# A change to a kernel

A Trainium2 kernel in Tile. Each change is traced through the code before it is run; then its result is given, and at the end why.

## The inputs

From the reference program:

~~~python
D_MODEL = 4096
BATCH = 1
SEQ = 256
DEPTH = 1
PLE_DIM = 256
HEAD_DIM = 128
D_MIX = D_MODEL
D_GDN = D_MIX // 2
D_ATT = D_MIX - D_GDN
GDN_V_HEADS = D_GDN // HEAD_DIM
GDN_K_HEADS = GDN_V_HEADS // 2
GDN_KEY_DIM = GDN_K_HEADS * HEAD_DIM
CONV_WIDTH = 5
CONV_DIM = 2 * GDN_KEY_DIM + D_GDN
GDN_CHUNK = 64
ATT_HEADS = D_ATT // HEAD_DIM
DILATED_PATTERNS = ((128, 1), (512, 4), (2048, 16))
ROPE_THETA = 10000.0
LN_EPS = 1e-5
RMS_EPS = 1e-6
NEG_INF = -1e30
SPLITS = (GDN_KEY_DIM, GDN_KEY_DIM, D_GDN, D_GDN, 2 * GDN_V_HEADS, 2 * GDN_V_HEADS,
          D_ATT, D_ATT, D_ATT, D_ATT)
N_IN = sum(SPLITS)
SPLIT_POINTS = tuple(int(c) for c in np.cumsum(SPLITS)[:-1])
kernel_name = 'hybrid_gdn_dilated_attention_encoder_layer'
_first_inputs = setup_inputs
_narrow_inputs = setup_inputs
~~~

The reference program's inputs, by name, type and shape:

~~~text
x: float32 [1, 256, 4096]
p: float32 [1, 1, 256, 256]
w_in: float32 [1, 4096, 14400]
conv_w: float32 [1, 5, 4096]
a_log: float32 [1, 2, 16]
dt_bias: float32 [1, 2, 16]
gdn_norm_w: float32 [1, 128]
w_out: float32 [1, 4096, 4096]
ln1_g: float32 [1, 4096]
ln1_b: float32 [1, 4096]
w_ple_gate: float32 [1, 4096, 4096]
w_ple_up: float32 [1, 256, 4096]
ln2_g: float32 [1, 4096]
ln2_b: float32 [1, 4096]
~~~

## The kernel

This version passes the check below. Parts that the changes do not touch are left out, as marked.

~~~python
from contextlib import ExitStack
import numpy as np
import concourse.bass as bass
import concourse.tile as tile
from concourse import mybir
F32 = mybir.dt.float32
F32R = mybir.dt.float32r
I32 = mybir.dt.int32
AF = mybir.ActivationFunctionType
ALU = mybir.AluOpType
AX = mybir.AxisListType
PSUM = bass.MemoryType.PSUM
P = 128
SEQ = 256
D = 4096
KT = D // P
NC = 512
KC = 2
NCH = KT // KC
NPAIR = 4
ALPHA = float(2.0 ** 0.25)
ISQ = float(128.0 ** -0.5)
L2_EPS = 1e-6
RMS_EPS = 1e-6
LN_EPS = 1e-5
PACE = 1.1
ZB = 1
def _const_layout():
    off, o = {}, 0
    for name, n in (
        ("ident", 128), ("m1", 256), ("m2", 256), ("lnc", 512), ("cos", 256), ("sin", 256),
        ("up32", 32), ("i32", 32), ("quad", 4), ("one", 2),
    ):
        off[name] = (o, n)
        o += n
    return off, o
COFF, CLEN = _const_layout()
def _constants():
# ... lines 39 to 58 left out
    c["one"] = np.ones((P, 2))
    return np.ascontiguousarray(np.concatenate([np.asarray(c[n], np.float32) for n in COFF], 1))
class Kernel:
    def __init__(self, tc, a, out):
        self.tc, self.nc, self.a, self.out = tc, tc.nc, a, out
        self.fg, self.bg = [], []
    def mmul(self, out, **kw):
        self.tc.keep_in_program_order(self.nc.tensor.matmul(out, **kw))
    def trans(self, out, in_, ident):
        self.tc.keep_in_program_order(self.nc.tensor.transpose(out, in_, ident))
    def slot(self):
        for q in (self.fg, self.bg):
            if not q:
                continue
            q[0][1] -= 1
            while q and q[0][1] <= 0:
                try:
                    q[0][1] = next(q[0][0])
                except StopIteration:
                    q.pop(0)
            if self.fg:
                break
    def later(self, gen, q=None):
        (self.bg if q is None else q).append([gen, 1])
    def drain(self):
        while self.bg or self.fg:
            self.slot()
    def prep(self, place=None):
        if not self.wq:
            return
        src, shape = self.wq.pop(0)
        nc = self.nc
        raw = self.wp.tile([P, KC * NC], F32, tag="raw", name="raw", bufs=3)
        nc.sync.dma_start(raw, src)
        if place is None:
            wh = self.wp.tile([P, KC * NC], F32R, tag="wh", name="wh", bufs=3)
            wl = self.wp.tile([P, KC * NC], F32R, tag="wl", name="wl", bufs=3)
        else:
            wh = self.xp.tile([P, KC * NC], F32R, tag=f"xh{place}", name="wh")
            wl = self.xp.tile([P, KC * NC], F32R, tag=f"xl{place}", name="wl")
        nc.scalar.copy(wh, raw)
        nc.vector.tensor_tensor(wl, raw, wh.bitcast(F32), op=ALU.subtract)
        m = shape[1]
        self.ready.append((wh.rearrange("p (k n) -> p k n", n=m), wl.rearrange("p (k n) -> p k n", n=m)))
    def chunk(self):
        while len(self.ready) < 3 and self.wq:
            self.prep()
        return self.ready.pop(0)
    def mm(self, accs, w, lhs, kts, first, last, ts=(0, 1), n=slice(0, NC)):
        wh, wl = w
        for j, kt in enumerate(kts):
            for t in ts:
                h, l = lhs(kt, t)
                s = first and j == 0
                e = last and j == len(kts) - 1
                self.mmul(accs[t][:, n], lhsT=h, rhs=wh[:, j, n], start=s, stop=False)
                self.mmul(accs[t][:, n], lhsT=h, rhs=wl[:, j, n], start=False, stop=False)
                self.mmul(accs[t][:, n], lhsT=l, rhs=wh[:, j, n], start=False, stop=e)
            self.slot()
    def group(self, lhs, accs=None, chunks=range(NCH), first=True, last=True, hook=None):
        accs = accs or self.accs()
        chunks = list(chunks)
        for c in chunks:
            self.mm(accs, self.chunk(), lhs, [2 * c, 2 * c + 1],
                    first and c == chunks[0], last and c == chunks[-1])
            if hook:
                hook(c)
        return accs
    def accs(self):
        return [self.pa.tile([P, NC], F32, tag="acc", name="acc") for _ in range(2)]
    def ps(self, *dims):
        t = self.pm.tile([P, NC], F32, tag="mx", name="mx")
        if len(dims) == 2:
            return t.rearrange("p (a b) -> p a b", b=dims[1])[:, :dims[0]]
        if len(dims) == 3:
            return t.rearrange("p (a b c) -> p a b c", b=dims[1], c=dims[2])[:, :dims[0]]
        return t
    def split(self, h, l, src):
        self.nc.scalar.copy(h, src)
        self.nc.vector.tensor_tensor(l, src, h.bitcast(F32), op=ALU.subtract)
    def rsqrt(self, x, n, pool, name="rs"):
        nc = self.nc
        tile = lambda k, dt=F32: pool.tile([P, n], dt, tag=name + k, name=name + k, bufs=2)
        hi, y0, t, t2, y1, r = tile("i", I32), tile("y", I32), tile("t"), tile("u"), tile("f"), tile("r")
        V = nc.vector
        V.tensor_scalar(hi, x.bitcast(I32), 1, None, op0=ALU.logical_shift_right)
        V.tensor_scalar(y0, hi, -1.0, float(0x5F3759DF), op0=ALU.mult, op1=ALU.add)
        y = y0.bitcast(F32)
        V.tensor_tensor(t, y, y, op=ALU.mult)
        V.scalar_tensor_tensor(t, t, -0.1875, x, op0=ALU.mult, op1=ALU.mult)
        V.scalar_tensor_tensor(y1, t, 0.5625, y, op0=ALU.add, op1=ALU.mult)
        V.tensor_tensor(t2, y1, y1, op=ALU.mult)
        V.scalar_tensor_tensor(t2, t2, 64.0 / 9, x, op0=ALU.mult, op1=ALU.mult)
        V.scalar_tensor_tensor(t, t2, -10.0 / 3, t2, op0=ALU.add, op1=ALU.mult)
        V.scalar_tensor_tensor(r, t, 5.0, y1, op0=ALU.add, op1=ALU.mult)
        return r
    def cst(self, name, *dims):
        o, n = COFF[name]
        t = self.consts[:, o:o + n]
        if len(dims) == 2:
            return t.rearrange("p (a b) -> p a b", b=dims[1])
        if len(dims) == 3:
            return t.rearrange("p (a b c) -> p a b c", b=dims[1], c=dims[2])
        return t
    def gates(self, acc):
        nc, cp, sp = self.nc, self.cp, self.mp
        tmp = sp.tile([P, 512], F32, tag="th", name="g_tmp", bufs=2)
        ab = tmp[:, 0:128].rearrange("p (a b) -> p a b", a=2)
        abT = sp.tile([64, SEQ], F32, tag="th", name="abT", bufs=2)
# ... lines 168 to 177 left out
        self.g = cp.tile([P, 2, 2, 16], F32, name="g")
        self.beta = cp.tile([P, 2, 2, 16], F32, name="beta")
        g2 = self.g.rearrange("p t d h -> p t (d h)")
        b2 = self.beta.rearrange("p t d h -> p t (d h)")
        V = nc.vector
        nc.scalar.activation(na, vec[:, 32:64], AF.Exp)
        V.tensor_tensor(w[0], ab[:, :, 0:32], vec[:, 0:32].unsqueeze(1).to_broadcast([P, 2, 32]), op=ALU.add)
        V.scalar_tensor_tensor(w[1], w[0], -1.0, w[0], op0=ALU.mult, op1=ALU.max)
        nc.scalar.activation(w[1], w[1], AF.Exp, scale=-1.0)
        V.tensor_scalar(w[2], w[1], 2.0, None, op0=ALU.add)
        V.reciprocal(w[2], w[2])
        V.tensor_tensor(w[1], w[1], w[2], op=ALU.mult)
        V.tensor_tensor(w[2], w[1], w[1], op=ALU.mult)
        V.tensor_scalar(w[3], w[2], 1.0 / 17, 1.0 / 15, op0=ALU.mult, op1=ALU.add)
        for k in (13, 11, 9, 7, 5, 3, 1):
            if k % 4 == 1:
                yield 1
            V.tensor_tensor(w[3], w[3], w[2], op=ALU.mult)
            V.tensor_scalar(w[3], w[3], 1.0 / k, None, op0=ALU.add)
        V.scalar_tensor_tensor(w[3], w[1], 2.0, w[3], op0=ALU.mult, op1=ALU.mult)
        V.scalar_tensor_tensor(w[3], w[0], 0.0, w[3], op0=ALU.max, op1=ALU.add)
        V.scalar_tensor_tensor(g2, w[3], -1.0, na.unsqueeze(1).to_broadcast([P, 2, 32]), op0=ALU.mult, op1=ALU.mult)
        V.tensor_scalar(w[0], ab[:, :, 32:64], -1.0, 80.0, op0=ALU.mult, op1=ALU.min)
        nc.scalar.activation(w[0], w[0], AF.Exp)
        V.tensor_scalar(w[0], w[0], 1.0, None, op0=ALU.add)
        V.reciprocal(b2, w[0])
        self.gh = cp.tile([P, 2, 2, 16], F32R, name="gh")
        self.gl = cp.tile([P, 2, 2, 16], F32R, name="gl")
        self.split(self.gh, self.gl, self.g)
        self.m1r = cp.tile([P, 2, P], F32R, name="m1r")
# ... lines 208 to 211 left out
        for d in range(2):
            a, b = d, 1 - d
            self.mmul(pe[:, d], lhsT=m2[:, d], rhs=self.g[:, b, d], start=True, stop=True)
            self.mmul(pe[:, 2 + d], lhsT=m1[:, d], rhs=self.g[:, a, d], start=True, stop=True)
        self.E = cp.tile([P, 4, 16], F32, name="E")
        self.nEd = cp.tile([P, 2, 16], F32, name="nEd")
# ... lines 218 to 220 left out
    def conv_silu(self, nat, base, i, dst):
# ... lines 222 to 227 left out
        cv = mp.tile([P, 2, SEQ], F32, tag="cv", name="cv", bufs=1)
        ws = [self.convw[:, base + i + c] for c in range(2)]
        for c in range(2):
            nc.scalar.activation(cv[:, c], ps[:, c], AF.Copy, scale=ws[c][:, 2:3])
        for j in (0, 1, 3, 4):
            s = j - 2
            lo, hi = max(0, -s), SEQ - max(0, s)
            for c in range(2):
                nc.vector.scalar_tensor_tensor(
                    cv[:, c, lo:hi], ps[:, c, lo + s:hi + s], ws[c][:, j:j + 1], cv[:, c, lo:hi], op0=ALU.mult, op1=ALU.add)
            yield 1
        th = mp.tile([P, 2, SEQ], F32, tag="th", name="th", bufs=2)
# ... lines 240 to 242 left out
    def gdn_kq(self, st, p, nat):
        nc, mp = self.nc, self.mp
        st.kqT = mp.tile([P, 2, 2, SEQ], F32, tag="kqT", name="kqT", bufs=1)
        for kh in range(2):
            yield from self.conv_silu(nat, p * 8, 2 * kh, st.kqT[:, kh])
        sq = mp.tile([P, 8, P], F32, tag="Q", name="sq", bufs=2)
# ... lines 249 to 254 left out
        S = mp.tile([P, 8], F32, tag="st_S", name="st_S", bufs=2)
# ... lines 256 to 258 left out
        st.vsc = mp.tile([P, 2, 2, 2], F32, tag="st_v", name="st_v", bufs=2)
        nc.vector.scalar_tensor_tensor(st.vsc.rearrange("p a b c -> p (a b c)"), S, 0.5, rs, op0=ALU.mult, op1=ALU.mult)
        r2 = mp.tile([P, 2, 2, 2], F32, tag="st_r2", name="st_r2", bufs=2)
        nc.vector.tensor_tensor(r2.rearrange("p a b c -> p (a b c)"), rs, rs, op=ALU.mult)
        st.rq = mp.tile([P, 2, 2, 2], F32, tag="st_q", name="st_q", bufs=2)
        nc.vector.tensor_scalar(st.rq.rearrange("p a b c -> p (a b c)"), rs, ISQ, None, op0=ALU.mult)
        st.c = mp.tile([P, 2, 2, 4], F32, tag="st_c", name="st_c", bufs=2)
# ... lines 266 to 270 left out
        st.ce = mp.tile([P, 2, 4], F32, tag="st_ce", name="st_ce", bufs=2)
# ... lines 272 to 274 left out
    def gdn_v(self, st, p, nat):
        nc, mp = self.nc, self.mp
        ident = self.cst("ident")
        st.V = mp.tile([P, 2, 4, P], F32, tag="V", name="V", bufs=1)
        for kh in range(2):
            vT = mp.tile([P, 2, SEQ], F32, tag="kqm", name="vT", bufs=2)
# ... lines 281 to 288 left out
    def delta(self, st, p, os_):
        nc, mp = self.nc, self.mp
        m2 = self.cst("m2", 2, P)
        KH = range(2)
# ... lines 293 to 296 left out
        for kh in KH:
            kq = st.kqT[:, kh]
            kx = mp.tile([P, 6, P], F32, tag="kx", name="kx", bufs=2)
            kd.append(kx[:, 0:2])
            ko.append(kx[:, 2:6].rearrange("p (j a) c -> p j a c", a=2))
            kqm.append(mp.tile([P, 2, 2, P], F32, tag="kqm", name="kqm", bufs=2))
# ... lines 303 to 311 left out
        for kh in KH:
            for d in range(2):
                G = mp.tile([P, 2, 2, 2, P], F32R, tag=("X", "Y")[d], name="G", bufs=2)
# ... lines 315 to 321 left out
        F, B, Q = [], [], []
        for kh in KH:
            fb = mp.tile([P, 2, 4, P], F32, tag="fb", name="fb", bufs=2)
# ... lines 325 to 335 left out
        b32 = mp.tile([P, 2, 4, 32], F32, tag="b32", name="b32", bufs=1)
        bs = mp.tile([P, 2, 8, 32], F32, tag="bs", name="bs", bufs=1)
        z = mp.tile([P, 2, 8, 32], F32, tag="z", name="z", bufs=1)
        r = mp.tile([P, 2, 8, 32], F32, tag="r", name="r", bufs=1)
        cr = mp.tile([P, 2, 8, 32], F32, tag="cr", name="cr", bufs=1)
# ... lines 341 to 357 left out
        fill = []
        for kh in KH:
            Q.append(mp.tile([P, 2, 4, P], F32, tag="Q", name="Q", bufs=2))
# ... lines 361 to 377 left out
        X = [mp.tile([P, 4, 2, P], F32, tag="X", name="X", bufs=2) for kh in KH]
        Y = [mp.tile([P, 4, 2, P], F32, tag="Y", name="Y", bufs=2) for kh in KH]
# ... lines 380 to 392 left out
        def runs(x, i):
            v = x[:, i]
            return bass.AP(tensor=v.tensor, offset=v.offset, ap=[list(v.ap[0]), [64, 2], [160, 2], [1, 32]])
        halves = lambda x, i: x[:, i].rearrange("p d (a c) -> p (d a) c", a=2)[:, 0:4:3]
        sub = lambda x, n: x.rearrange("p (a b c) -> p a b c", b=2, c=32) if n == 32 else x.rearrange("p (a c) -> p a c", a=2)
        for n, pick in ((32, runs), (64, halves)):
            S = []
            for kh in KH:
# ... lines 401 to 403 left out
                S.append(mp.tile([P, 4, P], F32, tag="S", name="S", bufs=2))
# ... lines 405 to 426 left out
        DH = [(d, h) for d in range(2) for h in range(2)]
        wa, us = [], []
        for kh in KH:
# ... lines 430 to 432 left out
            wu = mp.tile([P, 2, 2, 2, P], F32, tag="X", name="wu", bufs=2)
# ... lines 434 to 442 left out
        for kh in KH:
# ... lines 444 to 448 left out
            vb.append(mp.tile([P, 2, 2, P], F32, tag="S", name="vb", bufs=2))
# ... lines 450 to 457 left out
        for kh in KH:
# ... lines 459 to 461 left out
            wb.append(mp.tile([P, 2, 2, P], F32, tag="kqm", name="wb", bufs=2))
# ... lines 463 to 474 left out
    def gdn_rest(self, st, p):
        nc, mp = self.nc, self.mp
        ident = self.cst("ident")
        ms = mp.tile([P, 2, 2, 2], F32, tag="ms", name="ms", bufs=2)
        os_ = [mp.tile([P, 2, 2, P], F32, tag=f"o{kh}", name="o", bufs=1) for kh in range(2)]
        yield from self.delta(st, p, os_)
        for kh in range(2):
            sq = mp.tile([P, P], F32, tag="sqo", name="sqo", bufs=2)
# ... lines 483 to 486 left out
        t1 = mp.tile([P, 2, 2, 2], F32, tag="f_t", name="f_t", bufs=1)
        f = mp.tile([P, 2, 2, 2], F32, tag="f_f", name="f_f", bufs=1)
# ... lines 489 to 497 left out
        yt = mp.tile([P, 4, SEQ], F32, tag="yt", name="yt", bufs=1)
# ... lines 499 to 516 left out
    def keep(self, i, yt):
        if i % 4 < 3:
            self.nc.sync.dma_start(self.yd[i], yt.rearrange("p a b -> p (a b)"))
        else:
            self.ylast[i] = yt
    def zgate(self, accs, zs):
        nc = self.nc
        for t in range(2):
            th = self.mp.tile([P, 2 * SEQ], F32, tag="th", name="thz", bufs=2)
            nc.scalar.activation(th, accs[t], AF.Tanh, scale=0.5)
            nc.vector.scalar_tensor_tensor(zs[:, t], th, 1.0, accs[t], op0=ALU.add, op1=ALU.mult)
            yield 1
    def rope(self, accs, dst):
        nc = self.nc
        cos, sin = self.cst("cos", 2, P), self.cst("sin", 2, 2, 64)
        for t in range(2):
            x = accs[t].rearrange("p (h d) -> p h d", d=P)
            d = dst[:, t].rearrange("p (h d) -> p h d", d=P)
            tmp = self.mp.tile([P, 4, P], F32, tag="th", name="rtmp", bufs=2)
            nc.vector.tensor_tensor(d, x, cos[:, t].unsqueeze(1).to_broadcast([P, 4, P]), op=ALU.mult)
            for k in range(2):
                nc.vector.tensor_tensor(
                    tmp[:, :, k * 64:(k + 1) * 64], x[:, :, (1 - k) * 64:(2 - k) * 64],
                    sin[:, t, k].unsqueeze(1).to_broadcast([P, 4, 64]), op=ALU.mult)
            nc.vector.tensor_tensor(d, d, tmp, op=ALU.add)
            yield 2
    def att_T(self, st, nat, name, scale):
        nc = self.nc
        ident = self.cst("ident")
        dst = self.mp.tile([P, 4, SEQ], F32, tag="fb", name=name + "T", bufs=2)
        for hp in range(2):
            ps = self.ps(2, SEQ)
            for c in range(2):
                for t in range(2):
                    h = 2 * hp + c
                    self.trans(ps[:, c, t * P:(t + 1) * P], nat[:, t, h * P:(h + 1) * P], ident)
            nc.scalar.mul(dst[:, 2 * hp:2 * hp + 2], ps, scale)
            yield 1
        setattr(st, name, dst)
    def att_scores(self, st):
# ... lines 557 to 559 left out
        st.pt = []
        st.den = mp.tile([P, 4, 2], F32, tag="den", name="den", bufs=2)
        def scores(h):
            ps = self.ps(2, SEQ)
            for t in range(2):
                self.mmul(ps[:, t], lhsT=st.q[:, h, t * P:(t + 1) * P], rhs=st.k[:, h], start=True, stop=True)
            sm = mp.tile([P, 2, SEQ], F32, tag="S", name="sm", bufs=2)
            nm = mp.tile([P, 2], F32, tag="nm", name="nm", bufs=2)
            nc.vector.tensor_tensor(sm, ps, lnc, op=ALU.add)
            nc.vector.tensor_reduce(nm, sm, axis=AX.X, op=ALU.max, negate=True)
            for t in range(2):
                nc.scalar.activation(sm[:, t], sm[:, t], AF.Exp, bias=nm[:, t:t + 1], accum_out=st.den[:, h, t:t + 1])
            return sm
        sms = []
        for h in range(5):
            if h < 4:
                sms.append(scores(h))
                yield 2
            if h:
# ... lines 579 to 582 left out
                if h % 2:
                    pp = mp.tile([P, 2, 2, SEQ], F32, tag="X", name="pT", bufs=2)
                nc.scalar.copy(pp[:, 1 - h % 2], pt)
                st.pt.append(pp[:, 1 - h % 2])
                yield 1
    def att_av(self, st, b):
# ... lines 589 to 591 left out
        rd = mp.tile([P, 4, 2], F32, tag="rd", name="rd", bufs=2)
        nc.vector.reciprocal(rd, st.den)
        yt = mp.tile([P, 4, SEQ], F32, tag="nat", name="yt", bufs=2)
        for hp in range(2):
# ... lines 596 to 603 left out
            yn = mp.tile([P, 2, 2, P], F32, tag="kqm", name="yn", bufs=2)
# ... lines 605 to 611 left out
            for c in range(2):
                for t in range(2):
                    self.trans(pt[:, c, t * P:(t + 1) * P], yn[:, c, t], ident)
            nc.scalar.mul(yt[:, 2 * hp:2 * hp + 2], pt, 0.5)
            yield 1
        self.keep(4 + b, yt)
    def build(self):
        nc, tc, a = self.nc, self.tc, self.a
        with ExitStack() as ctx:
            self.cp = ctx.enter_context(tc.tile_pool(name="cp", bufs=1))
            self.xp = ctx.enter_context(tc.tile_pool(name="xp", bufs=1))
            dp = ctx.enter_context(tc.tile_pool(name="dp", bufs=1, space=bass.MemoryType.DRAM))
            self.yd = {i: dp.tile([P, 4 * SEQ], F32, name=f"yd{i}") for i in (0, 1, 2, 4, 5, 6)}
            self.ylast = {}
            self.wp = ctx.enter_context(tc.tile_pool(name="wp", bufs=1))
            self.pa = ctx.enter_context(tc.tile_pool(name="pa", bufs=4, space=PSUM))
            self.pm = ctx.enter_context(tc.tile_pool(name="pm", bufs=4, space=PSUM))
            with tc.tile_pool(name="mp", bufs=1) as self.mp:
                self.mixer()
            with tc.tile_pool(name="lp", bufs=1) as self.lp:
                self.tail()
    def xtiles(self):
        h, l = {}, {}
        def new(i):
            h[i] = self.xp.tile([P, 4, SEQ], F32R, tag=f"xh{i}", name=f"xh{i}")
            l[i] = self.xp.tile([P, 4, SEQ], F32R, tag=f"xl{i}", name=f"xl{i}")
        lhs = lambda kt, t: (h[kt // 4][:, kt % 4, t * P:(t + 1) * P], l[kt // 4][:, kt % 4, t * P:(t + 1) * P])
        return h, l, lhs, new
    def mixer(self):
        nc, a = self.nc, self.a
        self.ready = []
        big = lambda name, g, cs=range(NCH): [(a[name][g, c], (KC, NC)) for c in cs]
        self.wq = big("w1", 0) + [(a["wab"][i], (16, 64)) for i in range(2)]
        for g in range(1, 28):
            self.wq += big("w1", g)
        parts = ([0, 1, 2, 3, 4, 5, 8, 9, 10, 11, 12, 13], [6, 7, 14, 15])
        for cs in parts:
            for g in range(2):
                self.wq += big("w2", g, cs)
        for g in range(2, 8):
            self.wq += big("w2", g)
        self.wq += [(a["wup"][g], (KC, NC)) for g in range(4)]
        for g in range(8):
            self.wq += big("w3", g)
            if g < 4:
                self.wq.append((a["wup"][4 + g], (KC, NC)))
        xh, xl, lhs, new = self.xtiles()
        accs = self.accs()
        self.consts = self.cp.tile([P, CLEN], F32, name="consts")
        self.convw = self.cp.tile([P, 32, 5], F32, name="convw")
        self.normw = self.cp.tile([P, 1], F32, name="normw")
        self.lnT = self.cp.tile([P, 2, KT], F32, name="lnT")
        def load_x(i):
            raw = self.mp.tile([P, 2, SEQ], F32, tag="nat", name="xraw", bufs=2)
            nc.sync.dma_start(raw, a["xT"][i])
            if i % 2 == 0:
                new(i // 2)
            r = slice(2 * (i % 2), 2 * (i % 2) + 2)
            self.split(xh[i // 2][:, r], xl[i // 2][:, r], raw)
        for i in range(NCH):
            load_x(i)
            self.prep()
            if i:
                self.mm(accs, self.ready.pop(0), lhs, [2 * i - 2, 2 * i - 1], i == 1, False)
            if i == 8:
                nc.sync.dma_start(self.consts, a["consts"])
                nc.sync.dma_start(self.convw, a["convw"])
                nc.sync.dma_start(self.normw, a["normw"])
                nc.sync.dma_start(self.lnT, a["lnT"])
        self.mm(accs, self.chunk(), lhs, [2 * NCH - 2, 2 * NCH - 1], False, True)
        yh, yl, self.lhs_y, newy = self.xtiles()
        def ysplit(c):
            if c % 2 == 0 and c // 2 - 1 in (0, 1, 2, 4, 5, 6):
                i = c // 2 - 1
                raw = self.wp.tile([P, 4, SEQ], F32, tag="raw", name="yraw", bufs=3)
                nc.sync.dma_start(raw.rearrange("p a b -> p (a b)"), self.yd[i])
                newy(i)
                self.split(yh[i], yl[i], raw)
        class St:
            pass
        for b in range(4):
            st, sa = St(), St()
            for part in range(7):
                if b or part:
                    accs = self.group(lhs, hook=ysplit if (b, part) == (3, 6) else None)
                if part < 2:
                    nat = self.mp.tile([P, 2, NC], F32, tag="nat", name="nat", bufs=2)
                    for t in range(2):
                        nc.scalar.copy(nat[:, t], accs[t])
                    if b == 0 and part == 0:
                        gacc = self.ps()[0:64, 0:SEQ]
                        for c in range(2):
                            wh, wl = self.chunk()
                            for j in range(16):
                                kt = 16 * c + j
                                h, l = xh[kt // 4][:, kt % 4], xl[kt // 4][:, kt % 4]
                                for k, (w, x) in enumerate(((wh, h), (wl, h), (wh, l))):
                                    self.mmul(gacc, lhsT=w[:, j], rhs=x, start=kt + k == 0, stop=kt + k == KT + 1)
                        self.later(self.gates(gacc))
# ... lines 711 to 713 left out
                elif part < 4:
                    nat = self.mp.tile([P, 2, NC], F32, tag="nat", name="nat", bufs=2)
                    self.later(self.rope(accs, nat), self.fg)
                    self.later(self.att_T(sa, nat, "qk"[part - 2], ISQ if part == 2 else 1.0))
                elif part == 4:
                    sa.v = self.mp.tile([P, 2, NC], F32, tag="va", name="va", bufs=1)
# ... lines 720 to 722 left out
                else:
                    zs = self.mp.tile([P, 2, NC], F32, tag="zs", name="zs", bufs=ZB)
                    self.later(self.zgate(accs, zs), self.fg)
                    (st if part == 5 else sa).zs = zs
            self.later(self.att_av(sa, b))
        self.oacc = [self.accs(), self.accs()]
        for g in range(2):
            self.group(self.lhs_y, self.oacc[g], parts[0], True, False)
        self.drain()
        for i in (3, 7):
            newy(i)
            self.split(yh[i], yl[i], self.ylast[i])
    def tail(self):
        nc, a, lp = self.nc, self.a, self.lp
        ident = self.cst("ident")
        y = lp.tile([P, 2, 8, NC], F32, name="y")
        pT = lp.tile([P, 2, SEQ], F32, name="pT_")
        ph = lp.tile([P, 2, SEQ], F32R, name="ph")
        pl = lp.tile([P, 2, SEQ], F32R, name="pl")
        nc.sync.dma_start(pT, a["pT"])
        self.split(ph, pl, pT)
        st1, st2 = ([lp.tile([P, 8, 6], F32, name=f"st{i}_{t}") for t in range(2)] for i in range(2))
        lhs_p = lambda kt, t: (ph[:, kt, t * P:(t + 1) * P], pl[:, kt, t * P:(t + 1) * P])
        ple = []
        def embed():
            g = len(ple)
            accs = [self.ps(), self.ps()]
            self.mm(accs, self.chunk(), lhs_p, [0, 1], True, True)
            pe = lp.tile([P, 2, NC], F32, tag=f"ple{g % 4}", name="ple")
            for t in range(2):
                nc.scalar.mul(pe[:, t], accs[t], 0.5)
            ple.append(pe)
        rows = lp.tile([5, 8, NC], F32R, name="rows")
        sel = lp.tile([5, 2], F32, name="sel")
        nc.sync.dma_start(sel, a["sel"])
        n5 = lp.tile([P, 2, 5], F32R, name="n5")
        for t in range(2):
            nc.scalar.copy(n5[:, t, 3:5], self.cst("one"))
        def mk_rows(g):
            r5 = lp.tile([5, NC], F32, tag="xs", name="r5", bufs=5)
            nc.sync.dma_start(r5, a["rows"][:, g * NC:(g + 1) * NC])
            rh = lp.tile([5, NC], F32R, tag="rh", name="rh", bufs=1)
            rl = lp.tile([5, NC], F32, tag="rl", name="rl", bufs=1)
            nc.scalar.copy(rh, r5)
            nc.vector.tensor_tensor(rl, r5, rh.bitcast(F32), op=ALU.subtract)
            nc.vector.tensor_scalar(rl, rl, sel[:, 0:1], None, op0=ALU.mult)
            nc.vector.scalar_tensor_tensor(rows[:, g], rh.bitcast(F32), sel[:, 1:2], rl, op0=ALU.mult, op1=ALU.add)
        rest = range(NCH - 3, NCH)
        for g in range(8):
            xs = []
            for t in range(2):
                x = lp.tile([P, NC], F32, tag="xs", name="xs", bufs=5)
                nc.sync.dma_start(x, a["x"][t * P:(t + 1) * P, g * NC:(g + 1) * NC])
                xs.append(x)
            def fin(t):
                nc.vector.scalar_tensor_tensor(y[:, t, g], xs[t], ALPHA, accs[t], op0=ALU.mult, op1=ALU.add)
                nc.vector.bn_stats(st1[t][:, g], y[:, t, g])
            if g < 7:
                if g < 2:
                    accs = self.group(self.lhs_y, self.oacc[g], [6, 7, 14, 15], False, True)
                else:
                    accs = self.group(self.lhs_y)
                fin(0)
                fin(1)
                continue
            accs = self.group(self.lhs_y, None, range(NCH - 3), True, False)
            while len(self.ready) < 3:
                self.prep()
            ws = [self.ready.pop(0) for _ in rest]
            norms = []
            for t in range(2):
                for w, c in zip(ws, rest):
                    self.mm(accs, w, self.lhs_y, [2 * c, 2 * c + 1], False, c == NCH - 1, ts=(t,))
                    if t:
                        self.prep()
                fin(t)
                norms.append(self.ln_stats(st1[t], f"l1{t}"))
        hh, hl, lhs, newh = self.xtiles()
        for i in range(8):
            newh(i)
        def norm(g, ts=(0, 1)):
            for t in ts:
                rstd, nmr = norms[t]
                nc.scalar.activation(y[:, t, g], y[:, t, g], AF.Identity, scale=rstd, bias=nmr)
        def norm_T(g):
            for k2 in range(2):
                ps = self.ps(2, SEQ)
                for c in range(2):
                    for t in range(2):
                        j = 2 * k2 + c
                        self.trans(ps[:, c, t * P:(t + 1) * P], y[:, t, g, j * P:(j + 1) * P], ident)
                for c in range(2):
                    j = 2 * k2 + c
                    kt = 4 * g + j
                    gs, bs = self.lnT[:, 0, kt:kt + 1], self.lnT[:, 1, kt:kt + 1]
                    ht = lp.tile([P, NC], F32, tag="th2", name="ht", bufs=4)[:, 0:SEQ]
                    nc.vector.tensor_scalar(ht, ps[:, c], gs, bs, op0=ALU.mult, op1=ALU.add)
                    self.split(hh[g][:, j], hl[g][:, j], ht)
        norm(0)
        embed()
        embed()
        embed()
        norm_T(0)
        norm(1)
        embed()
        norm_T(1)
        norm(2)
        R = 6
        for g in range(8):
            gb = []
            for i in range(3):
                r = lp.tile([P, NC], F32, tag="xs", name=f"gb{i}", bufs=5)
                nc.sync.dma_start(r, a["lnr"][i:i + 1, g * NC:(g + 1) * NC].to_broadcast([P, NC]))
                gb.append(r)
            def resid(t):
                nc.gpsimd.tensor_tensor(y[:, t, g], y[:, t, g], gb[0], op=ALU.mult)
                nc.gpsimd.tensor_tensor(y[:, t, g], y[:, t, g], gb[1], op=ALU.add)
            def fin(t, n=slice(0, NC), st=None):
                th = lp.tile([P, NC], F32, tag="th2", name="th2", bufs=4)[:, n]
                yy = y[:, t, g, n]
                nc.scalar.activation(th, accs[t][:, n], AF.Tanh, scale=0.5)
                nc.vector.scalar_tensor_tensor(th, th, 1.0, ple[g][:, t, n], op0=ALU.add, op1=ALU.mult)
                nc.vector.scalar_tensor_tensor(yy, yy, ALPHA, th, op0=ALU.mult, op1=ALU.add)
                nc.vector.bn_stats(st2[t][:, g] if st is None else st, yy)
            accs = self.accs()
            if g < 7:
                for c in range(NCH):
                    if g == 0 and c % 2 == 0 and 2 + c // 2 < 8:
                        norm_T(2 + c // 2)
                        if 3 + c // 2 < 8:
                            norm(3 + c // 2)
                    self.mm(accs, self.chunk(), lhs, [2 * c, 2 * c + 1], c == 0, c == NCH - 1)
                for t in range(2):
                    resid(t)
                    fin(t)
                if g < 4:
                    embed()
                mk_rows(g)
                for t in range(2):
                    nc.vector.tensor_tensor(y[:, t, g], y[:, t, g], gb[2], op=ALU.mult)
        mk_rows(7)
        for t in range(2):
            resid(t)
        halves = [slice(i * SEQ, (i + 1) * SEQ) for i in range(2)]
        acc1 = [accs[1], self.accs()[0]]
        for c in range(NCH - R):
            w = self.chunk()
            self.mm(accs, w, lhs, [2 * c, 2 * c + 1], c == 0, False, ts=(0,))
            for i in range(2):
                self.mm([None, acc1[i]], w, lhs, [2 * c, 2 * c + 1], c == 0, False, ts=(1,), n=halves[i])
        for i in range(R - len(self.ready)):
            self.prep(None if len(self.ready) < 3 else i)
        rest = range(NCH - R, NCH)
        ws = [self.ready.pop(0) for _ in rest]
        zmul = lambda t: nc.gpsimd.tensor_tensor(y[:, t, 7], y[:, t, 7], gb[2], op=ALU.mult)
        for w, c in zip(ws, rest):
            self.mm(accs, w, lhs, [2 * c, 2 * c + 1], False, c == NCH - 1, ts=(0,))
        fin(0)
        st7 = lp.tile([P, 9, 6], F32, name="st7")
        nc.vector.tensor_copy(st7[:, 0:7], st2[1][:, 0:7])
        lt = [None, None]
        def rows_T(t):
            ps = self.ps()[0:5, 0:P]
            self.trans(ps, n5[:, t].bitcast(F32), ident)
            lt[t] = lp.tile([5, P], F32R, name=f"lt{t}")
            nc.scalar.copy(lt[t], ps)
        def out(t, g):
            q = self.ps()
            self.mmul(q, lhsT=lt[t], rhs=rows[:, g], start=True, stop=True)
            nc.vector.scalar_tensor_tensor(y[:, t, g], y[:, t, g], rs[t], q, op0=ALU.mult, op1=ALU.add)
            nc.sync.dma_start(self.out[t * P:(t + 1) * P, g * NC:(g + 1) * NC], y[:, t, g])
        rs = [self.ln_stats(st2[0], "l20", n5[:, 0])[0], None]
        zmul(0)
        for i in range(2):
            n = halves[i]
            accs[1] = acc1[i]
            for w, c in zip(ws, rest):
                if i and c == NCH - 2:
                    rows_T(0)
                if i and c == NCH - 1:
                    out(0, 0)
                    out(0, 1)
                self.mm(accs, w, lhs, [2 * c, 2 * c + 1], False, c == NCH - 1, ts=(1,), n=n)
            fin(1, n, st7[:, 7 + i])
        rs[1] = self.ln_stats(st7, "l21", n5[:, 1])[0]
        for g in range(2, 8):
            out(0, g)
        zmul(1)
        rows_T(1)
        for g in range(8):
            out(1, g)
    def ln_stats(self, st, name, n5=None):
        nc, lp = self.nc, self.lp
        V = nc.vector
        mv = lp.tile([P, 2], F32, name=name + "m")
        V.bn_aggr(mv, st)
        x = lp.tile([P, 1], F32, name=name + "v")
        V.tensor_scalar(x, mv[:, 1:2], LN_EPS, None, op0=ALU.add)
        rs = self.rsqrt(x, 1, lp, name)
        nmr = lp.tile([P, 1], F32, name=name + "n")
        V.scalar_tensor_tensor(nmr, mv[:, 0:1], -1.0, rs, op0=ALU.mult, op1=ALU.mult)
        if n5 is not None:
            m2, r2 = mv[:, 0:1].to_broadcast([P, 2]), rs.to_broadcast([P, 2])
            V.scalar_tensor_tensor(n5[:, 0:3:2], m2, -1.0, r2, op0=ALU.mult, op1=ALU.mult)
            V.tensor_tensor(n5[:, 1:2], nmr, n5[:, 0:1].bitcast(F32), op=ALU.subtract)
        return rs, nmr
def _tiles(w):
    n = w.shape[1]
    k = w.shape[0] // (KC * P)
    return w.reshape(k, KC, P, n).transpose(0, 2, 1, 3).reshape(k, P, KC * n)
def _arrays(inp):
    f = lambda n: np.asarray(inp[n])
    x = f("x")[0]
    w_in, w_out, w_g = f("w_in")[0], f("w_out")[0], f("w_ple_gate")[0]
    cols = []
    Z = slice
    q0, k0, v0, z0, a0, qb, kb, vb, zb = 0, 1024, 2048, 4096, 6144, 6208, 8256, 10304, 12352
    for b in range(4):
        cols.append([Z(o + (2 * b + j) * P, o + (2 * b + j + 1) * P) for j in range(2) for o in (k0, q0)])
        cols += [[Z(o + b * NC, o + (b + 1) * NC)] for o in (v0, qb, kb, vb, z0, zb)]
    w1 = np.empty((28, NCH, P, KC * NC), np.float32)
    for g, cs in enumerate(cols):
        w1[g] = _tiles(np.concatenate([w_in[:, c] for c in cs], 1))
    w2 = np.empty((8, NCH, P, KC * NC), np.float32)
    w3 = np.empty((8, NCH, P, KC * NC), np.float32)
    wup = np.empty((8, P, KC * NC), np.float32)
    for g in range(8):
        s = slice(g * NC, (g + 1) * NC)
        w2[g] = _tiles(w_out[:, s])
        w3[g] = _tiles(w_g[:, s])
        wup[g] = _tiles(f("w_ple_up")[0][:, s])[0]
    wab = w_in[:, a0:qb].reshape(2, 16, P, 64).transpose(0, 2, 1, 3).reshape(2, P, 1024)
    cw = f("conv_w")[0].T.reshape(32, P, 5)
# ... lines 956 to 960 left out
    arr = {
        "xT": x.T.reshape(16, 2, P, SEQ).transpose(0, 2, 1, 3),
        "x": x,
        "w1": w1, "w2": w2, "w3": w3, "wup": wup, "wab": wab,
        "consts": _constants(),
        "convw": cw,
# ... lines 967 to 969 left out
        "lnr": np.concatenate([f("ln1_g"), f("ln1_b"), f("ln2_g"), f("ln2_b")], 0),
        "rows": np.concatenate([f("ln2_g")] * 3 + [f("ln2_b")] * 2, 0),
        "sel": np.array([[0, 1], [0, 1], [1, 0], [0, 1], [1, 0]], np.float32),
        "pT": f("p")[0, 0].T.reshape(2, P, SEQ).transpose(1, 0, 2),
    }
    return {n: np.ascontiguousarray(v) for n, v in arr.items()}
def kernel(**inputs):
    import concourse.bacc as bacc
    from concourse.bass_utils import run_bass_kernel_spmd as run
    nc = bacc.Bacc("TRN2", target_bir_lowering=False, num_devices=1)
    arrays = _arrays(inputs)
    aps = {
        n: nc.dram_tensor("in_" + n, v.shape, mybir.dt.from_np(v.dtype), kind="ExternalInput").ap()
        for n, v in arrays.items()
    }
    out = nc.dram_tensor("out_y", (SEQ, D), F32, kind="ExternalOutput").ap()
    with tile.TileContext(nc) as tc:
        Kernel(tc, aps, out).build()
    r = run(nc, [{"in_" + n: v for n, v in arrays.items()}], core_ids=[0])
    return r.results[0]["out_y"].reshape(1, SEQ, D)
~~~

## The check

Each version is built for the chip and then run in the instruction-level simulator with its race detector on. The run must end, and the outputs must be finite and agree with the reference within bounds. A version can fail by a data race, a semaphore race, a deadlock, NaN or inf, wrong values, a read of memory that it has not written, or a refusal by the build. The simulator fills memory that was never written with NaN and refuses most reads of bytes that still belong to an earlier tile. Tile gives a tile its slot at its first write; tiles of one tag take their slots in the order in which the code first writes them, while other ready work may be reordered; a deadlock over slots is found when the kernel is built.

## Change 1, to the kernel above

~~~diff
--- before.py
+++ after.py
@@ -1,4 +1,5 @@
 from contextlib import ExitStack
+from functools import partial
 import numpy as np
 import concourse.bass as bass
 import concourse.tile as tile
@@ -62,6 +63,7 @@
     def __init__(self, tc, a, out):
         self.tc, self.nc, self.a, self.out = tc, tc.nc, a, out
         self.fg, self.bg = [], []
+        self.free, self.used, self.ready = [None] * 3, [], []
     def mmul(self, out, **kw):
         self.tc.keep_in_program_order(self.nc.tensor.matmul(out, **kw))
     def trans(self, out, in_, ident):
@@ -83,9 +85,12 @@
     def drain(self):
         while self.bg or self.fg:
             self.slot()
-    def prep(self, place=None):
+    def prep(self):
+        self.free += self.used
+        self.used.clear()
         if not self.wq:
             return
+        place = self.free.pop(0)
         src, shape = self.wq.pop(0)
         nc = self.nc
         raw = self.wp.tile([P, KC * NC], F32, tag="raw", name="raw", bufs=3)
@@ -99,11 +104,17 @@
         nc.scalar.copy(wh, raw)
         nc.vector.tensor_tensor(wl, raw, wh.bitcast(F32), op=ALU.subtract)
         m = shape[1]
-        self.ready.append((wh.rearrange("p (k n) -> p k n", n=m), wl.rearrange("p (k n) -> p k n", n=m)))
+        self.ready.append((place, [w.rearrange("p (k n) -> p k n", n=m) for w in (wh, wl)]))
     def chunk(self):
-        while len(self.ready) < 3 and self.wq:
+        self.fill()
+        return self.take()
+    def fill(self):
+        while self.wq and self.free + self.used:
             self.prep()
-        return self.ready.pop(0)
+    def take(self):
+        place, w = self.ready.pop(0)
+        self.used.append(place)
+        return w
     def mm(self, accs, w, lhs, kts, first, last, ts=(0, 1), n=slice(0, NC)):
         wh, wl = w
         for j, kt in enumerate(kts):
@@ -639,7 +650,6 @@
         return h, l, lhs, new
     def mixer(self):
         nc, a = self.nc, self.a
-        self.ready = []
         big = lambda name, g, cs=range(NCH): [(a[name][g, c], (KC, NC)) for c in cs]
         self.wq = big("w1", 0) + [(a["wab"][i], (16, 64)) for i in range(2)]
         for g in range(1, 28):
@@ -652,9 +662,10 @@
             self.wq += big("w2", g)
         self.wq += [(a["wup"][g], (KC, NC)) for g in range(4)]
         for g in range(8):
-            self.wq += big("w3", g)
-            if g < 4:
-                self.wq.append((a["wup"][4 + g], (KC, NC)))
+            ws = big("w3", g)
+            if 1 <= g < 5:
+                ws.insert(3, (a["wup"][3 + g], (KC, NC)))
+            self.wq += ws
         xh, xl, lhs, new = self.xtiles()
         accs = self.accs()
         self.consts = self.cp.tile([P, CLEN], F32, name="consts")
@@ -672,7 +683,7 @@
             load_x(i)
             self.prep()
             if i:
-                self.mm(accs, self.ready.pop(0), lhs, [2 * i - 2, 2 * i - 1], i == 1, False)
+                self.mm(accs, self.take(), lhs, [2 * i - 2, 2 * i - 1], i == 1, False)
             if i == 8:
                 nc.sync.dma_start(self.consts, a["consts"])
                 nc.sync.dma_start(self.convw, a["convw"])
@@ -765,8 +776,12 @@
             rl = lp.tile([5, NC], F32, tag="rl", name="rl", bufs=1)
             nc.scalar.copy(rh, r5)
             nc.vector.tensor_tensor(rl, r5, rh.bitcast(F32), op=ALU.subtract)
-            nc.vector.tensor_scalar(rl, rl, sel[:, 0:1], None, op0=ALU.mult)
-            nc.vector.scalar_tensor_tensor(rows[:, g], rh.bitcast(F32), sel[:, 1:2], rl, op0=ALU.mult, op1=ALU.add)
+            nc.scalar.mul(r5, rh.bitcast(F32), sel[:, 1:2])
+            nc.vector.scalar_tensor_tensor(rows[:, g], rl, sel[:, 0:1], r5, op0=ALU.mult, op1=ALU.add)
+        todo = []
+        def hook(c):
+            if todo:
+                todo.pop(0)()
         rest = range(NCH - 3, NCH)
         for g in range(8):
             xs = []
@@ -774,28 +789,26 @@
                 x = lp.tile([P, NC], F32, tag="xs", name="xs", bufs=5)
                 nc.sync.dma_start(x, a["x"][t * P:(t + 1) * P, g * NC:(g + 1) * NC])
                 xs.append(x)
-            def fin(t):
+            def fin(t, g=g, xs=xs, accs=None):
                 nc.vector.scalar_tensor_tensor(y[:, t, g], xs[t], ALPHA, accs[t], op0=ALU.mult, op1=ALU.add)
                 nc.vector.bn_stats(st1[t][:, g], y[:, t, g])
             if g < 7:
                 if g < 2:
-                    accs = self.group(self.lhs_y, self.oacc[g], [6, 7, 14, 15], False, True)
+                    accs = self.group(self.lhs_y, self.oacc[g], [6, 7, 14, 15], False, True, hook=hook)
                 else:
-                    accs = self.group(self.lhs_y)
-                fin(0)
-                fin(1)
+                    accs = self.group(self.lhs_y, hook=hook)
+                todo += [partial(fin, t, accs=accs) for t in range(2)]
                 continue
-            accs = self.group(self.lhs_y, None, range(NCH - 3), True, False)
-            while len(self.ready) < 3:
-                self.prep()
-            ws = [self.ready.pop(0) for _ in rest]
+            accs = self.group(self.lhs_y, None, range(NCH - 3), True, False, hook=hook)
+            self.fill()
+            ws = [self.take() for _ in rest]
             norms = []
             for t in range(2):
                 for w, c in zip(ws, rest):
                     self.mm(accs, w, self.lhs_y, [2 * c, 2 * c + 1], False, c == NCH - 1, ts=(t,))
                     if t:
                         self.prep()
-                fin(t)
+                fin(t, accs=accs)
                 norms.append(self.ln_stats(st1[t], f"l1{t}"))
         hh, hl, lhs, newh = self.xtiles()
         for i in range(8):
@@ -827,24 +840,29 @@
         embed()
         norm_T(1)
         norm(2)
-        R = 6
+        R = 7
         for g in range(8):
             gb = []
             for i in range(3):
                 r = lp.tile([P, NC], F32, tag="xs", name=f"gb{i}", bufs=5)
                 nc.sync.dma_start(r, a["lnr"][i:i + 1, g * NC:(g + 1) * NC].to_broadcast([P, NC]))
                 gb.append(r)
-            def resid(t):
+            def resid(t, g=g, gb=gb):
                 nc.gpsimd.tensor_tensor(y[:, t, g], y[:, t, g], gb[0], op=ALU.mult)
                 nc.gpsimd.tensor_tensor(y[:, t, g], y[:, t, g], gb[1], op=ALU.add)
-            def fin(t, n=slice(0, NC), st=None):
+            def fin(t, n=slice(0, NC), st=None, g=g, accs=None):
                 th = lp.tile([P, NC], F32, tag="th2", name="th2", bufs=4)[:, n]
                 yy = y[:, t, g, n]
                 nc.scalar.activation(th, accs[t][:, n], AF.Tanh, scale=0.5)
                 nc.vector.scalar_tensor_tensor(th, th, 1.0, ple[g][:, t, n], op0=ALU.add, op1=ALU.mult)
                 nc.vector.scalar_tensor_tensor(yy, yy, ALPHA, th, op0=ALU.mult, op1=ALU.add)
                 nc.vector.bn_stats(st2[t][:, g] if st is None else st, yy)
+            def zmul(t, g=g, r=gb[2], e=nc.vector):
+                e.tensor_tensor(y[:, t, g], y[:, t, g], r, op=ALU.mult)
             accs = self.accs()
+            for t in range(2):
+                if g:
+                    resid(t)
             if g < 7:
                 for c in range(NCH):
                     if g == 0 and c % 2 == 0 and 2 + c // 2 < 8:
@@ -852,32 +870,31 @@
                         if 3 + c // 2 < 8:
                             norm(3 + c // 2)
                     self.mm(accs, self.chunk(), lhs, [2 * c, 2 * c + 1], c == 0, c == NCH - 1)
+                    hook(c)
                 for t in range(2):
-                    resid(t)
-                    fin(t)
+                    if not g:
+                        resid(t)
+                todo += [partial(fin, t, accs=accs) for t in range(2)]
                 if g < 4:
-                    embed()
-                mk_rows(g)
-                for t in range(2):
-                    nc.vector.tensor_tensor(y[:, t, g], y[:, t, g], gb[2], op=ALU.mult)
-        mk_rows(7)
-        for t in range(2):
-            resid(t)
+                    todo.append(embed)
+                todo += [partial(mk_rows, g), partial(zmul, 0), partial(zmul, 1)]
         halves = [slice(i * SEQ, (i + 1) * SEQ) for i in range(2)]
         acc1 = [accs[1], self.accs()[0]]
+        todo.append(partial(mk_rows, 7))
         for c in range(NCH - R):
             w = self.chunk()
             self.mm(accs, w, lhs, [2 * c, 2 * c + 1], c == 0, False, ts=(0,))
             for i in range(2):
                 self.mm([None, acc1[i]], w, lhs, [2 * c, 2 * c + 1], c == 0, False, ts=(1,), n=halves[i])
-        for i in range(R - len(self.ready)):
-            self.prep(None if len(self.ready) < 3 else i)
+            hook(c)
+            if c % 2 and c // 2 < R - 3:
+                self.free.append(c // 2)
+        self.fill()
         rest = range(NCH - R, NCH)
-        ws = [self.ready.pop(0) for _ in rest]
-        zmul = lambda t: nc.gpsimd.tensor_tensor(y[:, t, 7], y[:, t, 7], gb[2], op=ALU.mult)
+        ws = [self.take() for _ in rest]
         for w, c in zip(ws, rest):
             self.mm(accs, w, lhs, [2 * c, 2 * c + 1], False, c == NCH - 1, ts=(0,))
-        fin(0)
+        fin(0, accs=accs)
         st7 = lp.tile([P, 9, 6], F32, name="st7")
         nc.vector.tensor_copy(st7[:, 0:7], st2[1][:, 0:7])
         lt = [None, None]
@@ -892,22 +909,22 @@
             nc.vector.scalar_tensor_tensor(y[:, t, g], y[:, t, g], rs[t], q, op0=ALU.mult, op1=ALU.add)
             nc.sync.dma_start(self.out[t * P:(t + 1) * P, g * NC:(g + 1) * NC], y[:, t, g])
         rs = [self.ln_stats(st2[0], "l20", n5[:, 0])[0], None]
-        zmul(0)
+        zmul(0, e=nc.gpsimd)
         for i in range(2):
             n = halves[i]
             accs[1] = acc1[i]
             for w, c in zip(ws, rest):
-                if i and c == NCH - 2:
+                if i and c == NCH - 4:
                     rows_T(0)
-                if i and c == NCH - 1:
-                    out(0, 0)
-                    out(0, 1)
+                if i and c >= NCH - 3:
+                    out(0, 2 * (c - NCH + 3))
+                    out(0, 2 * (c - NCH + 3) + 1)
                 self.mm(accs, w, lhs, [2 * c, 2 * c + 1], False, c == NCH - 1, ts=(1,), n=n)
-            fin(1, n, st7[:, 7 + i])
+            fin(1, n, st7[:, 7 + i], accs=accs)
         rs[1] = self.ln_stats(st7, "l21", n5[:, 1])[0]
-        for g in range(2, 8):
+        for g in range(6, 8):
             out(0, g)
-        zmul(1)
+        zmul(1, e=nc.gpsimd)
         rows_T(1)
         for g in range(8):
             out(1, g)
~~~

### Trace

1. Hunks in order.
- `partial` import; `free=[None]*3`, `used`, `ready` move to `__init__`.
- `prep`/`fill`/`take`: weight places become tokens; tags raw, wh, wl (bufs 3), xh/xl{place}.
- `wq`: wup[4..7] move to index 3 of w3 groups 1..4.
- mixer uses `take`.
- `mk_rows`: ScalarE mul writes r5; rows formed from rl, r5.
- `todo`/`hook`: first-loop `fin` deferred; tags xs (5), acc (4).
- Second loop: R=7, `resid` moved up for g>0, `fin`, `embed`, `mk_rows`, `zmul` deferred.
- Last group: places 0..3 freed; `out(0,·)` and `rows_T(0)` moved.

2. Tokens in the mixer. Can `free.pop(0)` meet an empty list? i=0: prep, free 2, no take. i=1: prep, free 1, take. i=2: used returns, free 2, pop, 1. Steady. After i=15 one ready, one used, one free; `chunk` fills to three ready. In the first tail loop at g=7, three takes, then three `prep` calls at t=1: the first returns all three tokens, each pops one. The list is never empty. Each such prep follows the t=1 matmuls on the chunk whose wh slot it reuses, as before.

3. Queue order against consumption. w2 ends, wup0..3 go to four `embed` calls. Group 0: 16 w3 chunks. todo after g=0: fin0, fin1, embed, mk_rows, zmul0, zmul1. In g=1: chunk c0, fin0; c1, fin1; c2, embed takes the fourth entry, index 3, which is wup[3+1]=wup4. Match. g<4 queues embed, run in groups 1..4, wup4..7. Match. ple4 uses tag ple0; fin(0) of both t, its readers, were issued at hooks 0 and 1. ple[7] exists by group 4, well before use.

4. First loop, deferred `fin`. Defaults bind g, xs; accs is bound by partial. g=0,1 have four hooks and two items; later groups have 16 or 13. todo is empty after g=7's group, before `ln_stats(st1)`. Tag acc: g=2 needs two slots; oacc[0] was read by fins during g=1, so they are free; fin(1) runs after chunk 0 and 1. Tag xs: four live at most in five slots. Into the second loop: gb0(0), gb1(0) displace xs of g=5 and 6, already read.

5. Second loop, tag xs, five slots, first writes in code order. Sequence: gb0(0), gb1(0), gb2(0), gb0(1), gb1(1), gb2(1), r5(0), gb0(2), ... gb0(0), gb1(0) are read by `resid` at the end of g=0. gb2(1) needs a free slot: gb0(0)'s, freed by the `resid` calls of g=0 on GpSimd, which need `norm(0)`, the transposes of `norm_T(0)` and the loads. r5(0) takes gb1(0)'s. For g≥1 resid runs at the top, so gb0, gb1 free early. Live at once: gb2(g-1), gb0..2(g), r5(g-1): five. With any-free allocation that fits. With strict rotation: gb0(2) waits on gb2(0), read by zmul(0) in group 1; gb1(2) on gb0(1); gb2(2) on gb1(1); r5(1) on gb2(1)? Counting: indices gb(0)=0,1,2; gb(1)=3,4,5; r5(0)=6; gb(2)=7,8,9; r5(1)=10. Index 10 follows index 5, gb2(1), whose readers zmul(1) come after mk_rows(1) in code on VectorE.

6. Resolving step 5. Tile gives a slot at first write from the free ones; at index 10 the slot of r5(0) (index 6) or gb0(2) is released independently of zmul(1). Live set at r5(1): gb2(1), gb0..2(2) at most, four, so a fifth slot exists. r5(0)'s readers need nothing later. Even in rotation zmul(1) has no data need of mk_rows(1), and other ready work may be reordered. At g=7: r5(6), then r5(7): live gb2(7), possibly gb0,1(7); gb2(6) read at hooks 3,4. No cycle.

7. `resid` at the top for g≥1. It writes y[:,t,g] in place. `norm(g)` and `norm_T(g)` for all g were issued before or inside group 0 (norm_T(7) at c=10, norm(7) at c=8), so reads precede it in code and Tile tracks the write-after-read. Order per block: resid, fin, zmul, as before. For g=7 resid runs at the top too; the old call after the loop is gone, so it runs once.

8. Tag acc at g=7. Group 6 holds two, `accs` two, `self.accs()[0]` a fifth, first written at c=0 half 1, before `hook(0)` issues fin0(6) in code. Live: acc(6)×2, accs[0], accs[1]. The fifth needs a release by fin0(6), whose reader is the ScalarE tanh. Does that tanh depend on anything behind the blocked matmul? It needs group 6's matmuls, done, and a th2 slot, free. TensorE is held in program order, but ScalarE is scheduled by readiness. Earlier ScalarE work at c=0 is the prep copy waiting on a wh slot read in group 6. The tanh is ready while the matmul has no slot, so the scheduler can place it first. This rests on reordering of ready work, which the check states; the release is not cyclic.

9. todo at g=7: fin0, fin1, mk_rows(6), zmul0, zmul1, mk_rows(7): six items, nine hooks (NCH−R=9). All run before `st2[1][:,0:7]` is copied.

10. Extra places. Freed after c=1,3,5,7: places 0..3. Chunk c reads kt 2c, 2c+1, tile hh[c//2]; after c=1 hh[0] has been read for t=0 and both halves of t=1, so xh0/xl0 are dead. Same for 1..3. Later chunks 9..15 read hh[4..7]. Size: [P,1024] f32r is 4 KiB, equal to [P,4,256].
Token run, queue holding w3[7] c0..15. At take c0: ready c0,c1,c2 (None). c1: prep c3. Free 0. c2: fill; free=[0,None]: c4→0, c5→None. c3: c6→None; free 1. c4: c7→1, c8→None; take c4 (place 0). c5: c9→0; free 2. c6: c10→2, c11→None (from c5). c7: c12→None; take c7 (place 1); free 3. c8: c13→3, c14→1; take c8. Final fill: c15→None. ws: c9(0), c10(2), c11, c12, c13(3), c14(1), c15. Three None tiles c11, c12, c15 fill exactly three wh slots; four places distinct. Reused places (c9 after c4, c14 after c7) follow their readers. Seven ready, seven taken.

11. `mk_rows`. `nc.scalar.mul` with a [5,1] pointer scale, as activation scale accepts per the Trainium skill, ScalarE: Activation LUTs. It overwrites r5 after the subtract reads it. rows = rl·sel0 + rh·sel1, the same value; both SBUF inputs start at partition 0.

12. Outputs. i=1: rows_T(0) at c=12; out(0,0..5) at c=13,14,15; then 6,7. All eight covered. n5[:,0], rs[0] are written earlier, rows 0..7 by hooks. q uses mx banks, separate from acc. `out(0,7)` follows zmul(0) on GpSimd with gb2(7). `accs[1]=acc1[i]` is read at each call. Left-out mixer lines are not judged; they call none of the printed changed signatures visibly.

13. Weighing. Queue order, tokens and values agree. The riskiest points are slot pressure: the fifth acc tile at g=7, c=0, written before fin0(6) in code, closed by that tanh having no dependence on it; and the xs tag at exactly five live. A build deadlock is the residual risk. The forecast is a pass.

Verdict before the run: it passes the check (chance of passing: 70 in 100).

### Result

The version passed the check.

## Why change 1 passed

A near version deadlocked:

~~~text
DeadlockException: Deadlock detected!
Tile wh_16874 (needed by I-16876, InstTensorCopy from kernel.py::100) is waiting for a slot of tag 'wh' (without tag= or offset=, a tile's tag is its name) of pool 'wp' (bufs=3); all of that tag's slots are held by wh_16814, wh_16862, wh_16868.
If the tiles on a line above must be live at the same time, raise bufs= for their tag or give some of them another tag.
  line 995, in kernel: with tile.TileContext(nc) as tc:
~~~

From that version to this one (the hunks that bear on the fault; 4 others are left out):

~~~diff
--- before.py
+++ after.py
@@ -64,4 +64,5 @@
         self.tc, self.nc, self.a, self.out = tc, tc.nc, a, out
         self.fg, self.bg = [], []
+        self.free, self.used, self.ready = [None] * 3, [], []
     def mmul(self, out, **kw):
         self.tc.keep_in_program_order(self.nc.tensor.matmul(out, **kw))
@@ -85,7 +86,10 @@
         while self.bg or self.fg:
             self.slot()
-    def prep(self, place=None):
+    def prep(self):
+        self.free += self.used
+        self.used.clear()
         if not self.wq:
             return
+        place = self.free.pop(0)
         src, shape = self.wq.pop(0)
         nc = self.nc
@@ -101,9 +105,15 @@
         nc.vector.tensor_tensor(wl, raw, wh.bitcast(F32), op=ALU.subtract)
         m = shape[1]
-        self.ready.append((wh.rearrange("p (k n) -> p k n", n=m), wl.rearrange("p (k n) -> p k n", n=m)))
+        self.ready.append((place, [w.rearrange("p (k n) -> p k n", n=m) for w in (wh, wl)]))
     def chunk(self):
-        while len(self.ready) < 3 and self.wq:
+        self.fill()
+        return self.take()
+    def fill(self):
+        while self.wq and self.free + self.used:
             self.prep()
-        return self.ready.pop(0)
+    def take(self):
+        place, w = self.ready.pop(0)
+        self.used.append(place)
+        return w
     def mm(self, accs, w, lhs, kts, first, last, ts=(0, 1), n=slice(0, NC)):
         wh, wl = w
@@ -880,9 +889,8 @@
             hook(c)
             if c % 2 and c // 2 < R - 3:
-                self.prep(c // 2)
-        while self.wq:
-            self.prep()
+                self.free.append(c // 2)
+        self.fill()
         rest = range(NCH - R, NCH)
-        ws = [self.ready.pop(0) for _ in rest]
+        ws = [self.take() for _ in rest]
         for w, c in zip(ws, rest):
             self.mm(accs, w, lhs, [2 * c, 2 * c + 1], False, c == NCH - 1, ts=(0,))
~~~

The weak spot is tag wh, three slots, in the last group with R=7. Seven chunks, c9..c15, stay in `ws` together; each is read again for t=1 after the t=0 matmuls on all seven, and TensorE is kept in program order, so none is released early and at most three may sit in wh. The token list keeps that: `self.free ... = [None] * 3`, `place = self.free.pop(0)`, and `self.used.append(place)` in `take`. A None token returns only after its chunk is taken. Run by hand, c9, c10, c13, c14 land in places 0, 2, 3, 1 and c11, c12, c15 in wh.

The near version called `self.prep(c // 2)` once per place and `chunk` refilled only while `len(self.ready) < 3`. If its unprinted lines match, places took c4, c6, c8, c10; c4, c6, c8 were consumed inside the loop and their places never reused. c9 went to wh, and `while self.wq: self.prep()` sent c11..c15 there too: six wh tiles in three slots. The message fits: "wh_16874" waits while three wh tiles hold all slots, likely c13 behind c9, c11, c12. The rule is the message's own: tiles live together need slots. That deadlock came at build, so no program existed. In the original kernel R=6 and `None if len(self.ready) < 3 else i` capped wh at three.

On a chip. No chip run of this version is shown, and a pass in the simulator leaves that open.

The trace in hindsight. Step 10 decided it; its token run recounts correctly: places 0, 2, 3, 1 and three wh tiles among seven. Step 13 ranked acc and xs above this, though wh is where the near version deadlocked.

Step 8 stands: recounted, it is five acc tiles on four slots, the fifth first written at c=0 before `hook(0)`. Step 6 is right that gb2(6) is read at hooks 3 and 4, but its live set at g=7 holds only for r5(7); r5(6) is written at hook 2, with gb2(6) still live: at most five tiles, which fits. The pass settles the acc and xs doubts for this build. Step 12 left mixer lines unjudged.

To carry over. When a change holds more prefetched tiles at once than a tag has bufs, by borrowing other tags' slots, run the placement by hand and count how many tiles of the original tag are live when the held set is complete.
